# A change to a kernel

A Trainium2 kernel in Tile. Each change is traced through the code before it is run; then its result is given, and at the end why.

## The inputs

From the reference program:

~~~python
D_MODEL = 1024
BATCH = 1
SEQ = 256
DEPTH = 1
N_META = 16
GROUP_SIZE = 16
SSM_WIDTH = D_MODEL
N_GROUPS = SSM_WIDTH // GROUP_SIZE
STATE = 64
DT_MIN = 0.001
DT_MAX = 0.1
HEAD_DIM = 64
N_Q_HEADS = D_MODEL // HEAD_DIM
N_KV_HEADS = 2
GQA = N_Q_HEADS // N_KV_HEADS
Q_WIDTH = N_Q_HEADS * HEAD_DIM
KV_WIDTH = N_KV_HEADS * HEAD_DIM
WINDOW = 128
ATTN_BLOCK = 128
ROT_DIM = HEAD_DIM // 4
ROPE_THETA = 500000.0
IN_WIDTH = SSM_WIDTH + Q_WIDTH + 2 * KV_WIDTH + 2 * D_MODEL
N_EXPERTS = 32
TOP_K = 4
D_FF = D_MODEL
SWIGLU_LIMIT = 7.0
SWIGLU_ALPHA = 1.702
EXPERT_BLOCK = 128
RMS_EPS = 1e-5
NEG_INF = -1e30
kernel_name = "hybrid_s5_swa_moe_block"
~~~

The reference program's inputs, by name, type and shape:

~~~text
x: float32 [1, 256, 1024]
meta_tokens: float32 [16, 1024]
norm_mix: float32 [1, 1024]
w_in: float32 [1, 1024, 4352]
ssm_lam_re: float32 [1, 64, 64]
ssm_lam_im: float32 [1, 64, 64]
ssm_log_dt: float32 [1, 64]
ssm_b_re: float32 [1, 64, 64, 16]
ssm_b_im: float32 [1, 64, 64, 16]
ssm_c_re: float32 [1, 64, 16, 64]
ssm_c_im: float32 [1, 64, 16, 64]
ssm_d: float32 [1, 64, 16]
w_glu: float32 [1, 1024, 1024]
b_glu: float32 [1, 1024]
attn_sinks: float32 [1, 16]
w_br_ssm: float32 [1, 1024, 1024]
w_br_attn: float32 [1, 1024, 1024]
w_out: float32 [1, 1024, 1024]
norm_ffn: float32 [1, 1024]
w_router: float32 [1, 1024, 32]
b_router: float32 [1, 32]
w_gate_up: float32 [1, 32, 1024, 2048]
b_gate_up: float32 [1, 32, 2048]
w_down: float32 [1, 32, 1024, 1024]
b_down: float32 [1, 32, 1024]
norm_final: float32 [1024]
~~~

## The kernel

This version passes the check below. Parts that the changes do not touch are left out, as marked.

~~~python
import math
from contextlib import ExitStack
from itertools import chain
import numpy as np
import concourse.bass as bass
import concourse.tile as tile
from concourse import mybir
from concourse.bass import ds
from concourse._compat import with_exitstack
F32 = mybir.dt.float32
F32R = mybir.dt.float32r
BF = mybir.dt.bfloat16
I32 = mybir.dt.int32
U32 = mybir.dt.uint32
AF = mybir.ActivationFunctionType
OP = mybir.AluOpType
AX = mybir.AxisListType
D = 1024
NM = 16
NT = 256
L = NM + NT
E = 32
TS = 64
LIMIT = 7.0
ALPHA = 1.702
EPS = 1e-5
# ... lines 27 to 30 left out
BW = 8 * 2048
# ... lines 32 to 61 left out
class Ring:
    def __init__(self, eng):
        self.eng = eng
        self.todo, self.held, self.free, self.used = [], [], [], 0
    def add(self, parts):
        self.todo.append(parts)
    def slots(self, aps):
        new = [Slot(a) for a in aps]
        self.free += new
        self.pump()
        return new
    def pump(self):
        while self.free and len(self.held) < len(self.todo):
            sl = self.free.pop(0)
# ... lines 76 to 78 left out
    def get(self):
        sl = self.held[self.used]
        self.used += 1
        return sl.ap, sl
    def done(self, sl):
        if sl.keep:
            self.free.append(sl)
            self.pump()
    def retire(self, sl):
        sl.keep = False
        if sl in self.free:
            self.free.remove(sl)
    def idle(self, sl):
        return sl not in self.held[self.used:]
# ... lines 93 to 103 left out
def hybrid_block(ctx: ExitStack, tc: tile.TileContext, x, meta, norm_mix, w_in, lam_re, lam_im, log_dt,
                 b_re, b_im, c_re, c_im, d_skip, w_glu, b_glu, sinks, w_br_ssm, w_br_attn, w_out,
                 norm_ffn, w_router, b_router, w_gate_up, b_gate_up, w_down, b_down, norm_final,
                 consts, out, n_exp=E, dbg=None):
    nc = tc.nc
    ctx.enter_context(tc.manual_schedule())
    V, S, T, G = nc.vector, nc.scalar, nc.tensor, nc.gpsimd
    def pool(name, bufs=1, **kw):
# ... lines 112 to 115 left out
    def dump(name, t):
        if dbg is not None and name in dbg:
            nc.sync.dma_start(out=dbg[name], in_=t)
    _, cp = pool("consts")
    ctx.push(_)
    U_ = 2048
    NB = 5
    _, rp = pool("ring")
    ctx.push(_)
    r0 = Arena(rp, NB * U_, "r0")
    ring = Ring(nc.sync)
    _, dp = pool("scratch", space=bass.MemoryType.DRAM)
    ctx.push(_)
    ph, ps = pool("psum", space=bass.MemoryType.PSUM)
    def cols(src, c0, n=256):
# ... lines 131 to 135 left out
    for i in range(4):
        ring.add(cols(w_glu[0], 256 * i))
    for i in range(4):
        ring.add(cols(w_br_ssm[0], 256 * i))
    for i in range(4):
        parts = []
        for par in range(2):
            ap = w_br_attn[0][512 * par:512 * par + 512, 256 * i:256 * i + 256].rearrange("(c p) n -> p c n", p=64)
            parts.append((lambda t, par=par: t[64 * par:64 * par + 64].rearrange("p (k n) -> p k n", n=256), ap))
        ring.add(parts)
    for i in range(4):
        ring.add(cols(w_out[0], 256 * i))
    def gu_unit(e, k):
        return [(lambda t: t, w_gate_up[0, e, 128 * k:128 * k + 128, :])]
# ... lines 150 to 162 stand in the diff
    hS, pS = pool("state")
    hs, p_s = pool("ssm", side="right")
    warm = cp.tile([128, 1], F32, name="warm")
    G.memset(warm, 0.0)
    S.activation(warm, warm, AF.Exp)
    nhalf = cp.tile([128, 1], F32, name="nhalf")
    G.memset(nhalf, -0.5)
    xt = cp.tile([128, 2, D], F32, name="xt")
    xm = pS.tile([128, 8, 128], F32, tag="k0", name="xm").rearrange("p a b -> p (a b)")
    xs = x[0].rearrange("(t p) d -> p t d", p=128)
    nc.sync.dma_start(out=xt[:, 0], in_=xs[:, 0])
    nc.sync.dma_start(out=xm[:NM], in_=meta)
    nc.sync.dma_start(out=xt[:, 1], in_=xs[:, 1])
    ct = cp.tile([128, _CK], F32, name="ct")
    nc.sync.dma_start(out=ct, in_=consts[:, :_CK])
    rows = aA(8 * L, 128)
    for i, a in enumerate((norm_mix, d_skip.rearrange("l g h -> l (g h)"), norm_ffn, b_glu)):
        nc.sync.dma_start(out=rows[8 * i:8 * i + 8], in_=a.rearrange("l (k p) -> (l k) p", p=128))
    lamt = aA(8 * L + 128, 3, 128)[:32]
    G.dma_start(out=lamt[:, 0], in_=lam_re[0].rearrange("(j a) p -> j (a p)", a=2))
    G.dma_start(out=lamt[:, 1], in_=lam_im[0].rearrange("(j a) p -> j (a p)", a=2))
    ldt = p_s.tile([32, 2], F32, name="ldt")
    G.dma_start(out=ldt, in_=log_dt[0].rearrange("(j a) -> j a", a=2))
    cv, o = {}, 0
    for n, wd in _CONST:
        cv[n] = ct[:, o:o + wd] if o < _CK else None
# ... lines 189 to 195 stand in the diff
    for i, a in enumerate((b_re, b_im)):
        t = stf[:32, 2048 * i:2048 * i + 2048]
        nc.sync.dma_start(out=t, in_=a[0].rearrange("(j a) p h -> j (a p h)", a=2))
        raw.append(t)
    for i, a in enumerate((c_re, c_im)):
        t = stf[:32, 2048 * (i + 2):2048 * (i + 3)]
        for par in range(2):
# ... lines 203 to 209 stand in the diff
        r = cp.tile([128, 1], F32, tag="rstd", name="rstd", bufs=3)
        V.tensor_scalar(ms[:n], ms[:n], 1.0 / D, EPS, op0=OP.mult, op1=OP.add)
        G.tensor_tensor(r[:n], ms[:n], nhalf[:n], op=OP.pow)
        return r
    def bank(tag, name, bufs):
        return ps.tile([128, 512], F32, tag=tag, name=name, bufs=bufs)
    def mm_bank():
        return bank("mm", "pu", 2)
    def tr_bank():
        return bank("tr", "pt", 2)
    def bank2():
        return ps.tile([128, 2, 512], F32, tag="sc", name="sc", bufs=2)
    ssq = cp.tile([128, 4], F32, name="ssq")
# ... lines 223 to 233 left out
    pt = tr_bank()
# ... lines 235 to 237 left out
    nmix, dsk, nffn, bglu = (vecs[:, 8 * i:8 * i + 8] for i in range(4))
    V.tensor_scalar(bglu, bglu, 0.5, None, op0=OP.mult)
# ... lines 240 to 242 left out
    for k in range(8):
        pt = bank2()[:, 0] if k % 2 else mm_bank()
# ... lines 245 to 251 left out
    pt = tr_bank()
# ... lines 253 to 262 left out
    G.dma_start(out=snk, in_=bass.AP(tensor=sinks.tensor, offset=sinks.offset, ap=[[0, 128], [1, 16]]))
# ... lines 264 to 274 left out
    def unit():
        w, sl = ring.get()
        return w.rearrange("p (k n) -> p k n", n=256), sl
    def u_unit(i):
        w, sl = unit()
        for m2 in range(2):
            m = 2 * i + m2
            pu = mm_bank()
# ... lines 283 to 313 left out
        V.tensor_scalar(n, r, 1.4426950408889634, MAGIC, op0=OP.mult, op1=OP.add)
        V.tensor_scalar(n, n, MAGIC, None, op0=OP.subtract)
# ... lines 316 to 320 left out
        V.tensor_scalar(n, n, 127.0, 8388608.0, op0=OP.add, op1=OP.mult)
        V.tensor_copy(ni, n)
        V.scalar_tensor_tensor(dst, q, 1.0, ni.bitcast(F32), op0=OP.add, op1=OP.mult)
# ... lines 324 to 331 left out
    V.tensor_scalar(n_, n_, MAGIC, None, op0=OP.subtract)
    for c in (-6.28125, -1.9350051879882812e-3, -3.0199159819e-7):
        V.scalar_tensor_tensor(th, n_, c, th, op0=OP.mult, op1=OP.add)
    V.tensor_scalar(th, th, 0.5, None, op0=OP.mult)
    t2, sn, cs = tmp("t2"), tmp("sn"), tmp("cs")
    V.tensor_tensor(t2, th, th, op=OP.mult)
    def poly(q, cf):
        V.tensor_scalar(q, t2, cf[0], None, op0=OP.mult)
# ... lines 340 to 343 left out
    V.scalar_tensor_tensor(sn, sn, 1.0, th, op0=OP.add, op1=OP.mult)
    poly(cs, [(-1.0) ** i / fc(2 * i) for i in range(7, 0, -1)])
    V.tensor_scalar(cs, cs, 1.0, None, op0=OP.add)
# ... lines 347 to 350 left out
    V.scalar_tensor_tensor(q_, sn, 2.0, cs, op0=OP.mult, op1=OP.mult)
# ... lines 352 to 356 left out
        V.tensor_tensor(dr, ar, br, op=OP.mult)
        V.tensor_tensor(t1, ai, bi, op=OP.mult)
        V.tensor_tensor(di, ar, bi, op=OP.mult)
        V.tensor_tensor(dr, dr, t1, op=OP.subtract)
        V.tensor_tensor(t2, ai, br, op=OP.mult)
        V.tensor_tensor(di, di, t2, op=OP.add)
# ... lines 363 to 369 left out
    V.tensor_scalar(nr, ar, 1.0, None, op0=OP.subtract)
    V.tensor_tensor(den, lam[:, 0], lam[:, 0], op=OP.mult)
    V.tensor_tensor(q_, lam[:, 1], lam[:, 1], op=OP.mult)
    V.tensor_tensor(den, den, q_, op=OP.add)
# ... lines 374 to 376 left out
    V.tensor_tensor(fr, fr, q_, op=OP.add)
    V.tensor_tensor(fr, fr, den, op=OP.mult)
    V.tensor_tensor(fi, ai, lam[:, 0], op=OP.mult)
    V.tensor_tensor(q_, nr, lam[:, 1], op=OP.mult)
    V.tensor_tensor(fi, fi, q_, op=OP.subtract)
    V.tensor_tensor(fi, fi, den, op=OP.mult)
# ... lines 383 to 387 left out
    def state_weights(ch):
# ... lines 389 to 392 left out
        pa = lambda ri: pw[:, ri, 0:8, js].rearrange("p k j -> p j k")[:, :, :, None].to_broadcast([128, 4, 8, 16])
# ... lines 394 to 399 left out
    V.tensor_tensor(t1, bct[2], bc16(ar), op=OP.mult)
    V.tensor_tensor(t2_, bct[3], bc16(ai), op=OP.mult)
    V.tensor_tensor(cc[:, 0, 1], t1, t2_, op=OP.subtract)
    V.tensor_tensor(t1, bct[2], bc16(ai), op=OP.mult)
    V.tensor_tensor(t2_, bct[3], bc16(ar), op=OP.mult)
# ... lines 405 to 422 left out
    w, sl = unit()
    kvT = aA(8 * L + 768, 2, L)
    for j in range(2):
        pu = mm_bank()
# ... lines 427 to 430 left out
    for j, dst in ((0, kt), (1, vt)):
        pt = mm_bank()
# ... lines 433 to 438 left out
    for j in range(32):
        c0 = 32 * (j % 4)
        for ri in range(2):
            T.matmul(pk[c0:c0 + 32, j // 4], bd[:, ri, j], cw[:, j, ri, 0],
                     start=(ri == 0), stop=(ri == 1), tile_position=(0, c0))
    for q in range(4):
        s = slice(32 * q, 32 * q + 32)
        V.tensor_tensor(k0[s, :, s], pk[s], cv["k0m"][s][:, None, :].to_broadcast([32, 8, 32]), op=OP.mult)
    def turned(ch):
        wb = WB.pop(ch)
        wbT = p_s.tile([128, 2, 4, 128], F32, tag="wbT", name="wbT", bufs=2)
        for ri in range(2):
            pt = ps.tile([128, 4, 128], F32, tag="tr", name="pt", bufs=2)
            for j in range(4):
                T.transpose(pt[:, j], wb[:, ri, j].rearrange("p k h -> p (k h)"), ident)
            S.activation(wbT[:, ri], pt, AF.Copy)
# ... lines 455 to 460 stand in the diff
            wbT[ch + 1] = turned(ch + 1)
        w = wbT.pop(ch)
        for j2 in range(2):
            pu = bank2()
            for j in (2 * j2, 2 * j2 + 1):
                for ri in range(2):
                    for par in range(2):
                        g = 2 * (4 * ch + j) + par
                        T.matmul(pu[64 * par:64 * par + 64, j % 2, NJ * ri:NJ * ri + NJ],
                                 w[:, ri, j, 64 * par:64 * par + 64],
                                 U[g // 16][:, g % 16], start=True, stop=True, tile_position=(0, 64 * par))
            j0 = 4 * ch + 2 * j2
# ... lines 473 to 478 stand in the diff
    V.tensor_scalar(a1[:, 1], pw[:, 1, 8], -1.0, None, op0=OP.mult)
    a8 = pS.tile([128, 32], F32, name="a8")
    V.tensor_copy(a8, pw[:, 0, 8])
    close(hs)
    hb, pB = pool("late", side="right")
    aB = Arena(pB, BW, "aB")
    ta, tb = aB(8192, 2, 32, 4), aB(8448, 2, 32, 4)
    rt = aB(8704, 4, 16, 8)
    def rotate(v, n, i, nh):
        c = rope[:n, i, 0][:, None, :].to_broadcast([n, nh, 8])
        s = rope[:n, i, 1][:, None, :].to_broadcast([n, nh, 8])
        x1, x2 = v[:, :, 0:8], v[:, :, 8:16]
        r = [rt[:n, a, :nh] for a in range(4)]
        for dst, a, b, op in ((r[0], x1, c, OP.mult), (r[1], x2, s, OP.mult), (r[2], x2, c, OP.mult),
                              (r[3], x1, s, OP.mult), (x1, r[0], r[1], OP.subtract), (x2, r[2], r[3], OP.add)):
            V.tensor_tensor(dst, a, b, op=op)
            yield
    def recur(b0, b1, side):
        for b in range(b0, b1):
            prev, cur = st[:, :, :, 4 * b - 4:4 * b], st[:, :, :, 4 * b:4 * b + 4]
            V.tensor_tensor(ta, prev, a8[:, None, :, None].to_broadcast([128, 2, 32, 4]), op=OP.mult)
            V.tensor_tensor(tb, prev, a1[:, :, :, None].to_broadcast([128, 2, 32, 4]), op=OP.mult)
            V.tensor_tensor(cur, cur, ta, op=OP.add)
            next(side, None)
            V.tensor_tensor(cur, cur, tb[:, ::-1], op=OP.add)
            next(side, None)
        for _ in side:
# ... lines 506 to 514 stand in the diff
    G.dma_start(out=wr, in_=w_router[0].rearrange("(k p) e -> p k e", p=128))
    k_rope = chain(*(rotate(kt[:n, i].rearrange("p (h f) -> p h f", f=64), n, i, 2) for i, n, c in spans))
    recur(1, 20, k_rope)
    for i in range(4):
        w, sl = unit()
        for t, n, c in spans[:2]:
            pu = mm_bank()
            for k in range(8):
                T.matmul(pu[:, :256], hnT[:, k, c:c + n], w[:, k], start=(k == 0), stop=(k == 7))
            S.activation(qt[:, t].rearrange("p (c a f) -> p c a f", c=8, a=2)[:, 4 * (i % 2):4 * (i % 2) + 4, i // 2],
                         pu[:, :256].rearrange("p (c f) -> p c f", f=64), AF.Copy)
        ring.done(sl)
# ... lines 527 to 531 left out
    def gate_steps(i0, i1):
        for i in range(i0, i1):
            w, sl = unit()
            for m2 in range(2):
                pu = mm_bank()
# ... lines 537 to 542 left out
    for _ in gate_steps(0, 4):
# ... lines 544 to 549 left out
    G.tensor_scalar(snk8, snk, 8.0, None, op0=OP.mult)
    kT = aB(15360, 2, L)
    G.memset(kT[64:, 0], 0.0)
    G.memset(kT[:64, 1], 0.0)
    pt = tr_bank()
    for i, n, c in ((1, 128, 0), (0, 128, 128), (2, NM, 256)):
        T.transpose(pt[:, c:c + n], kt[:n, i], ident[:n, :n])
    for par in range(2):
        S.activation(kT[64 * par:64 * par + 64, par], pt[64 * par:64 * par + 64, :L], AF.Copy)
    qT = aB(6144, 2, 8, 128)
    for i in range(2):
        for h in range(2):
            pt = tr_bank().rearrange("p (c n) -> p c n", c=4)
# ... lines 563 to 581 stand in the diff
        for mm in (m, m + 1):
            p = py[:, mm - m, :NT].rearrange("p (t i) -> p t i", t=2)
            T.matmul(p[:, 1], k0[:, mm], uT[:, mm, 1, PADJ + 8:], start=True, stop=False, skip_group_check=True)
# ... lines 585 to 590 left out
        yv = aB(8192 + 256 * (m % 4), 2, NT)
        g1 = aB(9216 + 256 * (m % 4), 2, NT)
# ... lines 593 to 606 left out
        for x_ in late:
            next(x_, None)
        late.append(gelu())
        next(late[-1])
    for _ in late[-1]:
        pass
    dump("zT", zT)
    close(hS)
# ... lines 615 to 621 stand in the diff
    steps = [(i, hg, par, c2) for i in (1, 0) for hg in range(2) for par in range(2) for c2 in range(2)]
    st_ = {}
    PT = [aB(8192 + 1536 * par, 4, 3, 128) for par in range(2)]
    def span(i):
        o0 = 128 if i == 0 else 0
        return o0, L - o0, ((1, 2) if i == 0 else (0, 1, 2))
    def scores(n):
        i, hg, par, c2 = steps[n]
        o0, nk, _ = span(i)
# ... lines 631 to 636 left out
    def maxima(n):
        i, hg, par, c2 = steps[n]
        o0, nk, _ = span(i)
# ... lines 640 to 645 left out
    def exps(n):
        o0, nk, _ = span(steps[n][0])
        sc, pe, sm = st_[n]
        pv = pe.rearrange("p c k n -> p c (k n)")
        for c in range(2):
            S.activation(pv[:, c, o0:L], sc[:, c, :nk], AF.Exp, bias=sm[:, 2, c:c + 1], scale=0.125,
                         accum_out=sm[:, 3, c:c + 1])
        S.activation(sm[:, 1], sm[:, 1], AF.Exp, scale=0.125)
    def normalise(n):
        o0 = span(steps[n][0])[0]
        _, pe, sm = st_[n]
# ... lines 657 to 661 left out
    def transposes(n):
        i, hg, par, c2 = steps[n]
        o0, _, kks = span(i)
        pe = st_.pop(n)[1]
        for c in range(2):
            pt = tr_bank()
# ... lines 668 to 675 left out
        for kk in kks:
# ... lines 677 to 682 left out
    wt, pus, act = {}, {}, {}
# ... lines 684 to 689 left out
    class Block:
        def __init__(self, kind, m):
            self.kind, self.m, self.i, self.h = kind, m, m // 2, m % 2
        def hi(self):
            w, sl = take((self.kind, self.i), self.h)
# ... lines 695 to 709 left out
        def mm(self):
            if self.kind == "out":
                if self.h == 0:
                    pus[self.i] = bank2()
                pu = pus[self.i]
# ... lines 715 to 735 left out
        def e1(self):
# ... lines 737 to 739 left out
            elif self.kind == "glu":
                self.x = pa.tile([128, NT], F32, tag="sg", name="sg", bufs=2)
                S.activation(self.x, self.pu, AF.Tanh, scale=0.25, bias=bglu[:, m:m + 1])
        def e2(self):
# ... lines 744 to 746 left out
            elif self.kind == "ssm":
                V.scalar_tensor_tensor(mT[:, m], gt[:, m], 1.0, self.pu, op0=OP.add, op1=OP.mult)
            elif self.kind == "attn":
                mx = pa.tile([128, NT], F32, tag="sg", name="mx", bufs=2)
                V.scalar_tensor_tensor(mx, gt[:, 8 + m], 1.0, self.pu, op0=OP.add, op1=OP.mult)
                V.scalar_tensor_tensor(mT[:, m], mT[:, m], 0.25, mx, op0=OP.mult, op1=OP.add)
# ... lines 753 to 766 stand in the diff
                V.tensor_tensor(lo[:, self.m], self.x, hi[:, self.m].bitcast(F32), op=OP.subtract)
        def turn_out(self):
            if self.kind == "out" and self.h:
# ... lines 770 to 782 stand in the diff
    cuts = {}
    for q in range(4):
        cuts.setdefault(q // 2, []).append(("n", 2 * q, hnT[:, 2 * q:2 * q + 2, NM:]))
# ... lines 786 to 794 stand in the diff
    blocks[1].hi()
    ring.slots([aB(12288, U_)])
    for n in range(B + 2):
        at = lambda d: blocks[n + d] if 0 <= n + d < B else None
# ... lines 799 to 818 left out
        for nm, k, src in cuts.get(n, []):
            V.tensor_tensor(act[nm][1][:, k:k + 2], src, act[nm][0][:, k:k + 2].bitcast(F32), op=OP.subtract)
# ... lines 821 to 827 left out
        if 0 <= n - 1 < N:
            transposes(n - 1)
        if at(-1):
# ... lines 831 to 851 stand in the diff
    V.tensor_scalar(ms, ms, 1.0 / D, EPS, op0=OP.mult, op1=OP.add)
    G.tensor_tensor(rs2, ms, nhalf.to_broadcast([128, 2]), op=OP.pow)
    lg = pa.tile([128, 2, E], F32, name="lg")
# ... lines 855 to 862 stand in the diff
        V.max(m8[:, t], lg[:, t])
    for t in range(2):
        V.max_index(i8[:, t], m8[:, t], lg[:, t])
# ... lines 866 to 872 stand in the diff
                        f8[:, t, 0:4, None].to_broadcast([128, 4, E]), op=OP.is_equal)
    for t in range(2):
        V.tensor_reduce(sel[:, t], oh[:, t].rearrange("p r e -> p e r"), axis=AX.X, op=OP.add)
    pl = tr_bank()
    T.matmul(pl[:, :E], cv["tri"], sel[:, 0], start=True, stop=True)
    T.matmul(pl[:, E:2 * E], cv["ones"], sel[:, 0], start=True, stop=False)
    T.matmul(pl[:, E:2 * E], cv["tri"], sel[:, 1], start=False, stop=True)
# ... lines 880 to 928 stand in the diff
                lhs = xk(k)
            else:
                lhs, rhs, fin = selr, b3, None
            for c, p_ in ((0, pg), (D, pu)):
                for hf in range(2):
                    T.matmul(p_[64 * hf:64 * hf + 64], lhs, rhs[:, c + 512 * hf:c + 512 * hf + 512],
                             start=(k == -1), stop=(k == 7), tile_position=(0, 64 * hf), skip_group_check=True)
            if fin:
                fin()
            if mid:
                mid(k)
        g = pm.tile([128, 512], F32, tag="gs", name="gs", bufs=2)
        s = pm.tile([128, 512], F32, tag="sgm", name="sgm", bufs=1)
        V.tensor_scalar(g, pg, LIMIT, None, op0=OP.min)
        S.activation(s, g, AF.Sigmoid, scale=ALPHA)
        V.tensor_tensor(g, g, s, op=OP.mult)
        V.tensor_scalar(s, pu, LIMIT, -LIMIT, op0=OP.min, op1=OP.max)
# ... lines 946 to 968 stand in the diff
                hf = 1 - pp if odd else pp
                T.matmul(py[64 * pp:64 * pp + 64], lhs, rhs[:, 512 * hf:512 * hf + 512],
# ... lines 971 to 1054 stand in the diff
            with tc.If(ce > TS):
                col = pm.tile([128, 4], F32, name="col")
                for t in range(2):
                    V.tensor_copy(col[:, t:t + 1], slot[:, t, ds(ei, 1)])
                    V.tensor_copy(col[:, 2 + t:3 + t], gate[:, t, ds(ei, 1)])
# ... lines 1060 to 1098 stand in the diff
_INS = ["x", "meta_tokens", "norm_mix", "w_in", "ssm_lam_re", "ssm_lam_im", "ssm_log_dt", "ssm_b_re", "ssm_b_im",
        "ssm_c_re", "ssm_c_im", "ssm_d", "w_glu", "b_glu", "attn_sinks", "w_br_ssm", "w_br_attn", "w_out",
        "norm_ffn", "w_router", "b_router", "w_gate_up", "b_gate_up", "w_down", "b_down", "norm_final"]
_OUTS = [((1, 256, 1024), "float32")]
def kernel(**inputs):
    import concourse.bacc as _bacc
    import concourse.tile as _tile
    from concourse.bass_utils import run_bass_kernel_spmd as _run
    nc = _bacc.Bacc("TRN2", target_bir_lowering=False, num_devices=1)
    arrays, args = {}, []
    for name in _INS + ["consts"]:
# ... lines 1110 to 1112 left out
        args.append(nc.dram_tensor(f"in_{name}_dram", a.shape, mybir.dt.from_np(a.dtype), kind="ExternalInput").ap())
    for i, (shape, dtype) in enumerate(_OUTS):
        dt = mybir.dt.from_np(np.dtype(dtype))
        args.append(nc.dram_tensor(f"out_{i}_dram", shape, dt, kind="ExternalOutput").ap())
# ... lines 1117 to 1120 left out
~~~

## The check

Each version is built for the chip and then run in the instruction-level simulator with its race detector on. The run must end, and the outputs must be finite and agree with the reference within bounds. A version can fail by a data race, a semaphore race, a deadlock, NaN or inf, wrong values, a read of memory that it has not written, or a refusal by the build. The simulator fills memory that was never written with NaN and refuses most reads of bytes that still belong to an earlier tile. Tile gives a tile its slot at its first write; tiles of one tag take their slots in the order in which the code first writes them, while other ready work may be reordered; a deadlock over slots is found when the kernel is built.

## Change 1, to the kernel above

~~~diff
--- before.py
+++ after.py
@@ -150,13 +150,17 @@
     def dn_unit(e, q):
         ap = w_down[0, e, 256 * q:256 * q + 256, :].rearrange("(c p) n -> p c n", p=128)
         return [(lambda t: t.rearrange("p (c n) -> p c n", c=2), ap)]
+    def dn_half(e, c):
+        return [(lambda t: t[:, :D], w_down[0, e, 128 * c:128 * c + 128, :])]
     for e in range(n_exp + 1):
         if e < n_exp:
             for k in range(8):
                 ring.add(gu_unit(e, k))
         if e:
-            for q in range(4):
+            for q in range(3 if e == n_exp else 4):
                 ring.add(dn_unit(e - 1, q))
+    for c in (6, 7):
+        ring.add(dn_half(n_exp - 1, c))
     _, pA = pool("mixer")
     ctx.push(_)
     aA = Arena(pA, AW, "aA")
@@ -189,7 +193,7 @@
         o += wd
     ident = cv["ident"]
     rope = cv["rope"].rearrange("p (t c f) -> p t c f", t=3, c=2)
-    ring.slots([r0(U_ * i, U_) for i in range(2)])
+    r0_slots = ring.slots([r0(U_ * i, U_) for i in range(2)])
     st = pS.tile([128, 2, 32, NJ], F32, name="st")
     stf = st.rearrange("p a b j -> p (a b j)")
     raw = []
@@ -203,7 +207,7 @@
             nc.sync.dma_start(out=t.rearrange("j (h a p) -> j h a p", h=16, a=2)[:, :, par],
                               in_=a[0].rearrange("(j a) h p -> j a h p", a=2)[:, par])
         raw.append(t)
-    ring.slots([r0(U_ * i, U_) for i in range(2, NB)])
+    r0_slots += ring.slots([r0(U_ * i, U_) for i in range(2, NB)])
     cw = pS.tile([128, 32, 2, 2, 32], F32, name="cw")
     cwf = cw.rearrange("p a b c d -> p (a b c d)")
     def rstd_of(ms, n):
@@ -455,6 +459,23 @@
         if ch + WBN < 8:
             WB[ch + WBN] = state_weights(ch + WBN)
         return wbT
+    bf = aA(8 * L + 768, 768)
+    bp = aA(8 * L + 1536, 1152).bitcast(BF).rearrange("p (c n) -> p c n", c=3)
+    b3 = cp.tile([96, 3 * D], BF, name="b3")
+    sel3 = cp.tile([96, E], BF, name="sel3")
+    bd3 = [dp.tile([3, E, n], BF, name=f"b3d{n}") for n in (2 * D, D)]
+    nc.sync.dma_start(out=bf[:, :512], in_=b_gate_up[0].rearrange("e (q n) -> (e q) n", q=4))
+    nc.sync.dma_start(out=bf[:, 512:], in_=b_down[0].rearrange("e (q n) -> (e q) n", q=4))
+    def bias_parts(q):
+        S.activation(sel3[32 * q:32 * q + 32], ident[:E, :E], AF.Copy)
+        S.activation(bp[:, q], bf, AF.Copy)
+        if q < 2:
+            V.tensor_tensor(bf, bf, bp[:, q], op=OP.subtract)
+            return
+        for d, c0, n in ((bd3[0], 0, 512), (bd3[1], 512, 256)):
+            nc.sync.dma_start(out=d.rearrange("c e (q n) -> (e q) c n", q=4), in_=bp[:, :, c0:c0 + n])
+        for d, c0, n in ((bd3[0], 0, 2 * D), (bd3[1], 2 * D, D)):
+            nc.sync.dma_start(out=b3[:, c0:c0 + n], in_=d.rearrange("c e n -> (c e) n"))
     wbT = {0: turned(0)}
     for ch in range(8):
         if ch < 7:
@@ -473,6 +494,8 @@
             S.activation(st[:, :, j0:j0 + 2], pu[:, :, :2 * NJ].rearrange("p j (r t) -> p r j t", r=2), AF.Copy)
         if ch == 1:
             load_U(3)
+        if ch > 4:
+            bias_parts(ch - 5)
     dump("s0", st)
     a1 = pS.tile([128, 2, 32], F32, name="a1")
     V.tensor_copy(a1[:, 0], pw[:, 1, 8])
@@ -506,9 +529,6 @@
             pass
     mk = aB(11264, 416)
     G.dma_start(out=mk, in_=consts[:, _CK:])
-    bf = aB(12288, 768)
-    G.dma_start(out=bf[:, :512], in_=b_gate_up[0].rearrange("e (q n) -> (e q) n", q=4))
-    G.dma_start(out=bf[:, 512:], in_=b_down[0].rearrange("e (q n) -> (e q) n", q=4))
     brt = cp.tile([128, E], F32, name="brt")
     G.dma_start(out=brt, in_=bass.AP(tensor=b_router.tensor, offset=b_router.offset, ap=[[0, 128], [1, E]]))
     wr = cp.tile([128, 8, E], F32, name="wr")
@@ -563,19 +583,6 @@
             for c in range(4):
                 T.transpose(pt[:, c], qt[:, i, 128 * (4 * h + c):128 * (4 * h + c) + 128], ident)
             S.activation(qT[:, i, 4 * h:4 * h + 4], pt, AF.Copy)
-    b3 = cp.tile([96, 3 * D], BF, name="b3")
-    sel3 = cp.tile([96, E], BF, name="sel3")
-    bp = aB(13056, 1152).bitcast(BF).rearrange("p (c n) -> p c n", c=3)
-    bd3 = [dp.tile([3, E, n], BF, name=f"b3d{n}") for n in (2 * D, D)]
-    for q in range(3):
-        S.activation(sel3[32 * q:32 * q + 32], ident[:E, :E], AF.Copy)
-        S.activation(bp[:, q], bf, AF.Copy)
-        if q < 2:
-            V.tensor_tensor(bf, bf, bp[:, q], op=OP.subtract)
-    for d, c0, n in ((bd3[0], 0, 512), (bd3[1], 512, 256)):
-        nc.sync.dma_start(out=d.rearrange("c e (q n) -> (e q) c n", q=4), in_=bp[:, :, c0:c0 + n])
-    for d, c0, n in ((bd3[0], 0, 2 * D), (bd3[1], 2 * D, D)):
-        nc.sync.dma_start(out=b3[:, c0:c0 + n], in_=d.rearrange("c e n -> (c e) n"))
     late = []
     for m in range(0, 8, 2):
         py = bank2()
@@ -615,7 +622,8 @@
     _, pK = pool("kept")
     ctx.push(_)
     ha, pa = pool("attn")
-    PE = [pa.tile([128, 2, 3, 128], F32, name=f"pe{i}") for i in range(2)]
+    late_ = pK.tile([128, U_], F32, name="late_")
+    PE = [late_[:, 768 * i:768 * i + 768].rearrange("p (c k n) -> p c k n", c=2, k=3) for i in range(2)]
     for t in PE:
         G.memset(t[:, :, 2, NM:], 0.0)
     aT = aA(8 * L + 768, 8, NT)
@@ -753,14 +761,15 @@
                 self.x = mT[:, m]
             elif self.kind == "out" and self.h:
                 cs_ = slice(256 * self.i, 256 * self.i + 256)
-                V.scalar_tensor_tensor(acc[:, :, cs_], pus[self.i][:, :, :256], 0.5, xt[:, :, cs_], op0=OP.mult, op1=OP.add)
+                V.scalar_tensor_tensor(xt[:, :, cs_], pus[self.i][:, :, :256], 0.5, xt[:, :, cs_], op0=OP.mult, op1=OP.add)
         def e3(self):
             if self.kind in ("glu", "attn"):
                 S.activation(act[{"glu": "s", "attn": "m"}[self.kind]][0][:, self.m], self.x, AF.Copy)
             elif self.kind == "out" and self.h:
                 cs_ = slice(256 * self.i, 256 * self.i + 256)
                 for t in range(2):
-                    S.activation(hn[:, t, cs_], acc[:, t, cs_], AF.Square, accum_out=sqp[:, t, self.i:self.i + 1])
+                    sq = pa.tile([128, NT], F32, tag="sg", name="sq", bufs=2)
+                    S.activation(sq, xt[:, t, cs_], AF.Square, accum_out=sqp[:, t, self.i:self.i + 1])
         def e4(self):
             if self.kind in ("glu", "attn"):
                 hi, lo = act[{"glu": "s", "attn": "m"}[self.kind]]
@@ -770,13 +779,13 @@
                 for k in (2 * self.i, 2 * self.i + 1):
                     pt = tr_bank()
                     for t in range(2):
-                        T.transpose(pt[:, 128 * t:128 * t + 128], acc[:, t, 128 * k:128 * k + 128], ident)
-                    S.activation(hT[:, k], pt[:, :NT], AF.Copy, scale=nffn[:, k:k + 1])
+                        T.transpose(pt[:, 128 * t:128 * t + 128], xt[:, t, 128 * k:128 * k + 128], ident)
+                    S.activation(hT[:, k % 2], pt[:, :NT], AF.Copy, scale=nffn[:, k:k + 1])
         def logits(self):
             if self.kind == "out" and self.h:
                 for k in (2 * self.i, 2 * self.i + 1):
                     for t in range(2):
-                        T.matmul(pl[t][:, :E], hT[:, k, 128 * t:128 * t + 128], wr[:, k], start=(k == 0), stop=(k == 7))
+                        T.matmul(pl[t][:, :E], hT[:, k % 2, 128 * t:128 * t + 128], wr[:, k], start=(k == 0), stop=(k == 7))
     blocks = ([Block("plain" if m < 2 else "gate", m) for m in range(8)]
               + [Block(kind, m) for kind in ("glu", "ssm", "attn", "out") for m in range(8)])
     B = len(blocks)
@@ -786,9 +795,7 @@
         cuts.setdefault(4 + q // 2, []).append(("z", 2 * q, zT[:, 2 * q:2 * q + 2]))
         cuts.setdefault(19 + q // 2, []).append(("a", 2 * q, aT[:, 2 * q:2 * q + 2]))
     names = {0: "n", 4: "z", 8: "s", 19: "a", 24: "m"}
-    acc = xt
-    hn = aA(0, 2, D)
-    hT = aB(0, 8, NT)
+    hT = aA(8 * L, 2, NT)
     sqp = pa.tile([128, 2, 4], F32, name="sqp")
     N = len(steps)
     blocks[0].hi()
@@ -831,21 +838,30 @@
             at(-1).turn_out()
         if at(-2):
             at(-2).logits()
+        if n == 8:
+            s_acc = ring.slots([aA(0, U_)])[0]
         if n == 17:
             dump("aT", aT)
+            s_y = ring.slots([late_])[0]
             ring.slots([aB(14336, U_), aB(4096, U_), aB(8192, U_), aB(10240, U_)])
         if n == 22:
             ring.slots([aA(8 * L + 768, U_)])
+        if n == 24:
+            ring.slots([aB(0, U_)])
         if n == 32:
             pl = [mm_bank(), mm_bank()]
         if n == 33:
             ring.slots([aB(2048, U_), aB(6144, U_)] + [pK.tile([128, U_], F32, tag="act", name="ws", bufs=4) for _ in range(2)])
-        if n == B:
-            ring.slots([pK.tile([128, U_], F32, tag="act", name="ws", bufs=4) for _ in range(2)])
+    xw = pK.tile([128, U_], F32, tag="act", name="xw", bufs=4)
+    xes = [xw[:, 1024 * i:1024 * i + 1024].rearrange("p (k n) -> p k n", k=8) for i in range(2)]
+    ring.retire(s_acc)
+    ring.retire(s_y)
+    acc = aA(0, 2, D)
+    ys = [late_[:, 1024 * i:1024 * i + 1024].rearrange("p (h n) -> p h n", h=2) for i in range(2)]
     gate = cp.tile([128, 2, E], F32, name="gate")
     sel = cp.tile([128, 2, E], F32, name="sel")
     slot = cp.tile([128, 2, E], F32, name="slot")
-    dump("h2", acc)
+    dump("h2", xt)
     ms = pa.tile([128, 2], F32, name="ms")
     rs2 = cp.tile([128, 2], F32, name="rs2")
     V.tensor_reduce(ms, sqp, axis=AX.X, op=OP.add)
@@ -855,8 +871,8 @@
     m8 = pa.tile([128, 2, 8], F32, name="m8")
     i8 = pa.tile([128, 2, 8], U32, name="i8")
     f8 = pa.tile([128, 2, 8], F32, name="f8")
-    sx = pa.tile([128, 2, 6], F32, name="sx")
-    oh = pa.tile([128, 2, 4, E], F32, name="oh")
+    sx = cp.tile([128, 2, 6], F32, name="sx")
+    oh = cp.tile([128, 2, 4, E], F32, name="oh")
     for t in range(2):
         V.scalar_tensor_tensor(lg[:, t], pl[t][:, :E], rs2[:, t:t + 1], brt, op0=OP.mult, op1=OP.add)
     for t in range(2):
@@ -866,7 +882,6 @@
     V.tensor_copy(f8, i8)
     V.tensor_scalar(sx[:, :, 4], m8[:, :, 0], -1.0, None, op0=OP.mult)
     for t in range(2):
-        S.activation(hn[:, t], acc[:, t], AF.Copy, scale=rs2[:, t:t + 1])
         S.activation(sx[:, t, 0:4], m8[:, t, 0:4], AF.Exp, bias=sx[:, t, 4:5], accum_out=sx[:, t, 5:6])
     for t in range(2):
         V.tensor_tensor(oh[:, t], cv["iota32"][:, None, :].to_broadcast([128, 4, E]),
@@ -880,49 +895,51 @@
     plv = pl[:, :2 * E].rearrange("p (t e) -> p t e", t=2)
     V.scalar_tensor_tensor(slot, plv, 1.0, sel, op0=OP.add, op1=OP.mult)
     V.tensor_scalar(slot, slot, 1.0, None, op0=OP.subtract)
-    V.reciprocal(sx[:, :, 5], sx[:, :, 5])
-    V.tensor_tensor(sx[:, :, 0:4], sx[:, :, 0:4], sx[:, :, 5, None].to_broadcast([128, 2, 4]), op=OP.mult)
-    for t in range(2):
-        V.tensor_tensor(oh[:, t], oh[:, t], sx[:, t, 0:4, None].to_broadcast([128, 4, E]), op=OP.mult)
-        V.tensor_reduce(gate[:, t], oh[:, t].rearrange("p r e -> p e r"), axis=AX.X, op=OP.add)
-    dump("gate", gate)
+    def gates():
+        V.reciprocal(sx[:, :, 5], sx[:, :, 5])
+        V.tensor_tensor(sx[:, :, 0:4], sx[:, :, 0:4], sx[:, :, 5, None].to_broadcast([128, 2, 4]), op=OP.mult)
+        for t in range(2):
+            V.tensor_tensor(oh[:, t], oh[:, t], sx[:, t, 0:4, None].to_broadcast([128, 4, E]), op=OP.mult)
+        for t in range(2):
+            V.tensor_reduce(gate[:, t], oh[:, t].rearrange("p r e -> p e r"), axis=AX.X, op=OP.add)
+        dump("gate", gate)
     dump("slot", slot)
     close(ha)
     close(ph)
     hm, pm = pool("moe")
     hp2, pq = pool("psum2", space=bass.MemoryType.PSUM)
-    xes = [aB(1024 * i, 8, 2 * TS) for i in range(2)]
-    def one_hot(dst, slotcol, base):
+    def bank(tag, name):
+        return pq.tile([128, 512], F32, tag=tag, name=name, bufs=2)
+    def one_hot(dst, col, scale):
         for t in range(2):
-            V.tensor_scalar(dst[:, t], cv["iota64"], float(base), slotcol(t), op0=OP.add, op1=OP.is_equal)
+            V.tensor_scalar(dst[:, t], cv["iota64"], col(t), scale(t), op0=OP.is_equal, op1=OP.mult)
+    rs_col = lambda t: rs2[:, t:t + 1]
     def gather(xe, oh, n):
-        for k in range(0, 8, 2):
-            pg = pq.tile([128, 2, 256], F32, tag="t", name="pg", bufs=2)
-            for kk in range(2):
+        w = 512 // n
+        for k0_ in range(0, 8, w):
+            pg = bank("t", "pg").rearrange("p (k n) -> p k n", k=w)
+            for k in range(k0_, k0_ + w):
                 for t in range(2):
-                    T.matmul(pg[:, kk, :n], hn[:, t, 128 * (k + kk):128 * (k + kk) + 128], oh[:, t],
-                             start=(t == 0), stop=(t == 1))
-            for kk in range(2):
-                S.activation(xe[:, k + kk, :n], pg[:, kk, :n], AF.Copy, scale=nffn[:, k + kk:k + kk + 1])
+                    T.matmul(pg[:, k - k0_], xt[:, t, 128 * k:128 * k + 128], oh[:, t], start=(t == 0), stop=(t == 1))
+                if k % 2 and k < k0_ + w - 1:
+                    yield
+            V.tensor_tensor(xe[:, k0_:k0_ + w], pg, nffn[:, k0_:k0_ + w, None].to_broadcast([128, w, n]), op=OP.mult)
             yield
-    def gates_T(gT, oh_a, oh_b, gc_a, gc_b):
+    def gates_T(gT, a, ga, b=None, gb=None):
         og = pm.tile([128, 2, 3, TS], F32, tag="og", name="og")
-        for t in range(2):
-            if oh_b is None:
-                V.tensor_scalar(og[:, t], oh_a[:, t][:, None, :].to_broadcast([128, 3, TS]), gc_a(t), None, op0=OP.mult)
-                V.memset(og[:, t, 1], 0.0)
-            else:
-                V.tensor_scalar(og[:, t, 0], oh_a[:, t], gc_a(t), None, op0=OP.mult)
-                V.tensor_scalar(og[:, t, 1], oh_b[:, t], gc_b(t), None, op0=OP.mult)
-                V.tensor_scalar(og[:, t, 2], oh_a[:, t], gc_a(t), None, op0=OP.mult)
-        pt = pq.tile([128, 2, 2, 128], F32, tag="t", name="pt", bufs=2)
+        one_hot(og[:, :, 0], a, ga)
+        one_hot(og[:, :, 2], a, ga)
+        if b is None:
+            V.memset(og[:, :, 1], 0.0)
+        else:
+            one_hot(og[:, :, 1], b, gb)
+        pt = bank("t", "pt").rearrange("p (h t n) -> p h t n", h=2, t=2)
         for hf in range(2):
             for t in range(2):
                 T.transpose(pt[:, hf, t], og[:, t].rearrange("p a s -> p (a s)")[:, 64 * hf:64 * hf + 128], ident)
         S.activation(gT, pt, AF.Copy)
-    def gate_up(xk, wk, selr, mid=None, evac=None):
-        pg = pq.tile([128, 512], F32, tag="g", name="pgt", bufs=2)
-        pu = pq.tile([128, 512], F32, tag="u", name="pup", bufs=2)
+    def gate_up(xk, wk, selr, mid=None):
+        pg, pu = bank("g", "pgt"), bank("u", "pup")
         for k in range(-1, 8):
             if k >= 0:
                 rhs, fin = wk(k)
@@ -946,23 +963,19 @@
         V.scalar_tensor_tensor(g, s, 1.0, g, op0=OP.add, op1=OP.mult)
         return g
     def hid_T(hid):
-        pt = pq.tile([128, 4, 128], F32, tag="t", name="pt", bufs=2)
+        pt = bank("t", "pt").rearrange("p (q n) -> p q n", q=4)
         for q in range(4):
             T.transpose(pt[:, q], hid[:, 128 * q:128 * q + 128], ident)
         hT_ = pm.tile([128, 4, 128], F32, tag="hT", name="hT", bufs=2)
         S.activation(hT_, pt, AF.Copy)
         return hT_
-    def down(hT_, wq, selr, y, odd):
-        py = pq.tile([128, 512], F32, tag="y", name="py", bufs=2)
+    def down(hT_, wc, selr, y, odd):
+        py = bank("y", "py")
         for c in range(-1, 8):
             fin = None
             if c >= 0:
-                if c % 2 == 0:
-                    w, f_ = wq(c // 2)
-                    w = w.rearrange("p (c n) -> p c n", c=2)
-                else:
-                    fin = f_
-                lhs, rhs = hT_[:, c % 4, 64 * (c // 4):64 * (c // 4) + 64], w[:, c % 2]
+                rhs, fin = wc(c)
+                lhs = hT_[:, c % 4, 64 * (c // 4):64 * (c // 4) + 64]
             else:
                 lhs, rhs = selr, b3[:, 2 * D:]
             for pp in range(2):
@@ -971,84 +984,125 @@
                          start=(c == -1), stop=(c == 7), tile_position=(0, 64 * pp), skip_group_check=True)
             if fin:
                 fin()
-        for pp in range(2):
-            hf = 1 - pp if odd else pp
-            r = slice(64 * pp, 64 * pp + 64)
-            S.activation(y[r, hf], py[r], AF.Copy)
-    def combine(gT, y):
-        for hf in range(2):
-            for t in range(2):
-                pc = pq.tile([128, 512], F32, tag="y", name="pc", bufs=2)
+        S.activation(y[:64, odd], py[:64], AF.Copy)
+        V.tensor_copy(y[64:, 1 - odd], py[64:])
+    started = []
+    def combine(gT, y, then=None):
+        for t in range(2):
+            for hf in range(2):
+                pc = bank("y", "pc")
                 T.matmul(pc, gT[:, hf, t], y[:, hf], start=True, stop=True)
-                a = acc[:, t, 512 * hf:512 * hf + 512]
-                V.tensor_tensor(a, a, pc, op=OP.add)
+                cs_ = slice(512 * hf, 512 * hf + 512)
+                V.tensor_tensor(acc[:, t, cs_], (acc if started else xt)[:, t, cs_], pc, op=OP.add)
+                if then:
+                    then(t, hf)
+        started.append(1)
     XE, GT, HID, Y = {}, {}, {}, {}
     selrow = lambda e: sel3[:, e:e + 1].to_broadcast([96, TS])
+    slot_col = lambda e: (lambda t: slot[:, t, e:e + 1])
+    gate_col = lambda e: (lambda t: gate[:, t, e:e + 1])
+    def gates_of(e0, n):
+        gT = pm.tile([128, 2, 2, 128], F32, tag="gT", name="gT", bufs=3)
+        gates_T(gT, *((slot_col(e0), gate_col(e0), slot_col(e0 + 1), gate_col(e0 + 1))[:2 * n]))
+        GT[e0] = gT
     def group(e0, n):
-        oh = pm.tile([128, 2, 2, TS], F32, tag="oh4", name="oh4", bufs=1)
-        for j in range(n):
-            one_hot(oh[:, :, j], lambda t, e=e0 + j: slot[:, t, e:e + 1], 0)
+        oh4 = pm.tile([128, 2, 2, TS], F32, tag="oh4", name="oh4", bufs=1)
         xe = xes[(e0 // 2) % 2]
         for j in range(n):
             XE[e0 + j] = xe[:, :, TS * j:TS * j + TS]
-        yield from gather(xe, oh[:, :, :n].rearrange("p t j s -> p t (j s)"), n * TS)
-        for j in range(0, n, 2):
-            e = e0 + j
-            gT = pm.tile([128, 2, 2, 128], F32, tag="gT", name="gT", bufs=4)
-            gc = lambda e: (lambda t: gate[:, t, e:e + 1])
-            gates_T(gT, oh[:, :, j], oh[:, :, j + 1] if j + 1 < n else None, gc(e), gc(e + 1))
-            GT[e] = gT
-            yield
+            one_hot(oh4[:, :, j], slot_col(e0 + j), rs_col)
+        yield from gather(xe[:, :, :n * TS], oh4[:, :, :n].rearrange("p t j s -> p t (j s)"), n * TS)
+        gates_of(e0, n)
+        yield
+    def first_group(n):
+        oh4 = pm.tile([128, 2, 2, TS], F32, tag="oh4", name="oh4", bufs=1)
+        for j in range(n):
+            XE[j] = xes[0][:, :, TS * j:TS * j + TS]
+            one_hot(oh4[:, :, j], slot_col(j), rs_col)
+            yield from gather(XE[j], oh4[:, :, j], TS)
+            if j == 0:
+                yield "first"
+                gates()
+        gates_of(0, n)
+        yield
     def ring_w(_):
         w, sl = ring.get()
         return w, lambda: ring.done(sl)
-    groups, e0 = {}, 0
-    while e0 < n_exp:
-        n = min(2, n_exp - e0)
-        groups[e0] = n
-        e0 += n
-    for _ in group(0, groups[0]):
+    def ring_d(last):
+        cur = {}
+        def wc(c):
+            if c % 2 == 0 or (last and c == 7):
+                cur["w"], cur["s"] = ring.get()
+            half = c % 2 if not (last and c == 7) else 0
+            fin = (lambda sl=cur["s"]: ring.done(sl)) if c % 2 or (last and c == 6) else None
+            return cur["w"][:, D * half:D * half + D], fin
+        return wc
+    groups = {e: min(2, n_exp - e) for e in range(0, n_exp, 2)}
+    pend = first_group(groups[0])
+    while next(pend) != "first":
         pass
-    pend = None
+    ov = out[0].rearrange("(t p) d -> p t d", p=128)
+    ssf = cp.tile([128, 2, 2], F32, name="ssf")
+    cnt = cp.tile([128, E], I32, name="cnt")
+    cmax = cp.tile([128, 1], F32, name="cmax")
+    imax = cp.tile([128, 1], I32, name="imax")
+    more = None
     for e in range(n_exp + 1):
         f = e - 1
         if e < n_exp:
-            nxt = [g for g in groups if g > e]
-            if nxt and pend is None and nxt[0] - e <= 1:
-                pend = group(nxt[0], groups[nxt[0]])
+            if e + 1 in groups:
+                pend = group(e + 1, groups[e + 1])
             def mid(k):
                 if k == 2 and f >= 0:
                     HID[f] = hid_T(HID[f])
                 if k == 4 and e >= 3 and e % 2:
                     combine(GT.pop(e - 3), Y.pop(e - 3))
-                if k in (0, 3, 5, 6, 7) and pend is not None:
+                if k in (0, 3, 5, 6, 7):
                     next(pend, None)
             HID[e] = gate_up(lambda k: XE[e][:, k], ring_w, selrow(e), mid)
+            if e == 0:
+                for _ in pend:
+                    pass
         else:
             HID[f] = hid_T(HID[f])
         if f >= 0:
             if f % 2 == 0:
-                Y[f] = pm.tile([128, 2, 512], F32, tag="ys", name="ys", bufs=2)
+                assert ring.idle(s_y) or f
+                Y[f] = ys[f // 2 % 2]
                 if f == n_exp - 1:
                     V.memset(Y[f], 0.0)
-            down(HID.pop(f), ring_w, selrow(f), Y[f - f % 2], f % 2)
-            if pend is not None and e < n_exp and e + 1 in groups:
-                for _ in pend:
-                    pass
-                pend = None
+            down(HID.pop(f), ring_d(f == n_exp - 1), selrow(f), Y[f - f % 2], f % 2)
+            for _ in pend if e % 2 else ():
+                pass
+        if e == min(n_exp, 8):
+            pl = bank("t", "pl")
+            T.matmul(pl[:, :E], cv["ones"], sel[:, 0], start=True, stop=False)
+            T.matmul(pl[:, :E], cv["ones"], sel[:, 1], start=False, stop=True)
+            V.tensor_copy(cnt, pl[:, :E])
+            V.tensor_reduce(cmax, pl[:, :E], axis=AX.X, op=OP.max)
+            V.tensor_copy(imax, cmax)
+            more = nc.values_load(imax[0:1, 0:1], min_val=0, max_val=NT)
+    spare = [sl.ap for sl in ring.free if sl not in r0_slots]
+    nfr = spare[0][0:1, :D]
+    nc.sync.dma_start(out=nfr, in_=norm_final.rearrange("(o d) -> o d", o=1))
+    nf = [bank("g", "nf"), bank("g", "nf")]
+    for hf in range(2):
+        T.matmul(nf[hf], cv["ones"][0:1], nfr[:, 512 * hf:512 * hf + 512], start=True, stop=True)
+    def final(t, hf):
+        sq = pm.tile([128, 512], F32, tag="gs", name="sq", bufs=2)
+        S.activation(sq, acc[:, t, 512 * hf:512 * hf + 512], AF.Square, scale=1.0 / 32, accum_out=ssf[:, t, hf:hf + 1])
+        if hf == 0:
+            return
+        r = cp.tile([128, 1], F32, tag="rstd", name="rstd", bufs=3)
+        V.tensor_scalar(ssf[:, t, 0:1], ssf[:, t, 0:1], EPS, ssf[:, t, 1:2], op0=OP.add, op1=OP.add)
+        G.tensor_tensor(r, ssf[:, t, 0:1], nhalf, op=OP.pow)
+        for h in range(2):
+            o = spare[1 + t][:, 512 * h:512 * h + 512]
+            V.scalar_tensor_tensor(o, acc[:, t, 512 * h:512 * h + 512], r, nf[h], op0=OP.mult, op1=OP.mult)
+            nc.sync.dma_start(out=ov[:, t, 512 * h:512 * h + 512], in_=o)
     for e in sorted(GT):
-        combine(GT.pop(e), Y.pop(e))
+        combine(GT.pop(e), Y.pop(e), final)
     dump("acc", acc)
-    cnt = pm.tile([128, E], I32, name="cnt")
-    cmax = pm.tile([128, 1], F32, name="cmax")
-    imax = pm.tile([128, 1], I32, name="imax")
-    pl = pq.tile([128, 512], F32, tag="t", name="pl", bufs=2)
-    T.matmul(pl[:, :E], cv["ones"], sel[:, 0], start=True, stop=False)
-    T.matmul(pl[:, :E], cv["ones"], sel[:, 1], start=False, stop=True)
-    V.tensor_copy(cnt, pl[:, :E])
-    V.tensor_reduce(cmax, pl[:, :E], axis=AX.X, op=OP.max)
-    V.tensor_copy(imax, cmax)
-    more = nc.values_load(imax[0:1, 0:1], min_val=0, max_val=NT)
     with tc.If(more > TS):
         with tc.For_i(0, E, 1) as ei:
             ce = nc.values_load(cnt[0:1, ds(ei, 1)], min_val=0, max_val=NT)
@@ -1060,39 +1114,32 @@
                 srow = pm.tile([96, TS], BF, name="srow")
                 V.tensor_copy(srow, sel3[:, ds(ei, 1)].to_broadcast([96, TS]))
                 for b in range(1, NT // TS):
-                    oh = pm.tile([128, 2, 2, TS], F32, tag="oh4", name="oh4", bufs=1)[:, :, 0]
-                    one_hot(oh, lambda t: col[:, t:t + 1], b * TS)
-                    xe = xes[0]
-                    for _ in gather(xe, oh, TS):
+                    V.tensor_scalar(col[:, 0:2], col[:, 0:2], float(TS), None, op0=OP.subtract)
+                    s_col, g_col = (lambda t: col[:, t:t + 1]), (lambda t: col[:, 2 + t:3 + t])
+                    oh4 = pm.tile([128, 2, 2, TS], F32, tag="oh4", name="oh4", bufs=1)[:, :, 0]
+                    one_hot(oh4, s_col, rs_col)
+                    xe = xes[0][:, :, :TS]
+                    for _ in gather(xe, oh4, TS):
                         pass
                     def wk(k):
                         w = r0(U_ * (k % NB), U_)
                         nc.sync.dma_start(out=w, in_=w_gate_up[0, ds(ei, 1), 128 * k:128 * k + 128, :].rearrange(
                             "a p n -> p (a n)"))
                         return w, None
-                    def wq(q):
-                        w = r0(U_ * (q % NB), U_)
-                        nc.sync.dma_start(out=w.rearrange("p (c n) -> p c n", c=2),
-                                          in_=w_down[0, ds(ei, 1), 256 * q:256 * q + 256, :].rearrange(
-                                              "a (c p) n -> p (a c) n", p=128))
+                    def wc(c):
+                        w = r0(U_ * (c % NB), D)
+                        nc.sync.dma_start(out=w, in_=w_down[0, ds(ei, 1), 128 * c:128 * c + 128, :].rearrange(
+                            "a p n -> p (a n)"))
                         return w, None
-                    gT = pm.tile([128, 2, 2, 128], F32, tag="gT", name="gT", bufs=4)
-                    gates_T(gT, oh, None, lambda t: col[:, 2 + t:3 + t], None)
-                    hid = gate_up(lambda k: xe[:, k, :TS], wk, srow)
-                    y = pm.tile([128, 2, 512], F32, tag="ys", name="ys", bufs=2)
-                    V.memset(y, 0.0)
-                    down(hid_T(hid), wq, srow, y, 0)
-                    combine(gT, y)
-    nf = r0(0, D)
-    S.dma_start(out=nf, in_=bass.AP(tensor=norm_final.tensor, offset=norm_final.offset, ap=[[0, 128], [1, D]]))
-    ov = out[0].rearrange("(t p) d -> p t d", p=128)
-    ssf = pm.tile([128, 2], F32, name="ssf")
-    for t in range(2):
-        sq = r0(U_ * (t + 1), D)
-        S.activation(sq, acc[:, t], AF.Square, accum_out=ssf[:, t:t + 1])
-        r = rstd_of(ssf[:, t:t + 1], 128)
-        V.scalar_tensor_tensor(sq, acc[:, t], r, nf, op0=OP.mult, op1=OP.mult)
-        nc.sync.dma_start(out=ov[:, t], in_=sq)
+                    gT = pm.tile([128, 2, 2, 128], F32, tag="gT", name="gT", bufs=3)
+                    gates_T(gT, s_col, g_col)
+                    hid = gate_up(lambda k: xe[:, k], wk, srow)
+                    V.memset(ys[0], 0.0)
+                    down(hid_T(hid), wc, srow, ys[0], 0)
+                    combine(gT, ys[0])
+        for t in range(2):
+            for hf in range(2):
+                final(t, hf)
     close(hp2)
     close(hm)
     close(hb)
~~~

### Trace

1. Hunks in order.
- h1: the last expert's final `dn_unit` becomes two `dn_half` units.
- h2, h3: the five `r0` slots are kept in `r0_slots`.
- h4, h5: the bias split moves into the state loop; `bf` is `aA(8L+768, 768)`, `bp` is `aA(8L+1536, 1152)`.
- h6, h7: the old bias code is removed.
- h8: `PE` becomes views of `late_` (pool `pK`).
- h9: the residual is updated in place in `xt`; `sq` uses tag "sg".
- h10, h11: `hT` is `aA(8L, 2, NT)`, indexed `k % 2`; `hn` is removed.
- h12: new slots `aA(0)`, `late_`, `aB(0)`; `xw` uses tag "act"; `acc = aA(0, 2, D)`; `ys` lie in `late_`.
- h13, h14: `sx` and `oh` move to `cp`; `gates()` is deferred.
- h15: `one_hot`, `gather`, `gates_T`, `down`, `combine` and the groups are rewritten; `final` and `nf` (tag "g") are new.
- h16: the overflow path is rewritten and followed by `final`.

2. Ring count. The last expert queues 3 + 2 = 5 units. `ring_d(True)` gets at c = 0, 2, 4, 6, 7 and releases at 1, 3, 5, 6, 7. For c = 6 and c = 7 `half` is 0, matching `t[:, :D]`. The counts agree.

3. Does `bf` land on live data? 8L = 2176, so `bf` is 2944..3712 and `bp` 3712..4864. `kvT = aA(8L+768, 2, L)` is 2944..3488. Its transposes into `kt`, `vt` (lines 430 to 438) are traced before the new DMA, so that is a tracked write-after-read on tile `aA`. `aT` (2944..4992) is written later. The placement of `kt`, `vt`, `qt` is left out. The old `bp` sat 768 after `bf` as well.

4. `bias_parts` runs at ch = 5, 6, 7 with q = 0, 1, 2. No cast occurs on the moved sync DMAs: fp32 to fp32, bf16 to bf16. The DRAM tiles `bd3` are written, then read, both traced.

5. `hT` at 2176..2688 covers `rows` and `lamt`, consumed at the start. Does `k % 2` lose data? At trip n, `at(-1).turn_out()` precedes `at(-2).logits()`. Block m = 1 turns at trip n+1 and is read at n+2, where `at(-1)` is m = 2 with h = 0 and writes nothing. m = 3 overwrites at n+3, after the read.

6. New slots. `aA(0, U_)` at n = 8, `late_` at n = 17 and `aB(0, U_)` at n = 24 depend on the last reads of earlier occupants, in lines left out. With N = 16 steps, `transposes(n - 1)` ends at n = 16, before `late_` is handed over at 17. Tag "act" gets two `ws` plus `xw`, one fewer than before.

7. Can a retired slot still hold weights when reused? `retire` only stops refills. `s_y` is guarded by `assert ring.idle(s_y) or f`. After n = 17 the ring has 5 + 1 + 1 + 1 + 4 = 12 visible slots, and 18 after n = 33. At the retire, all mixer units are consumed, so held units are at most the first 18 or so expert units: gu0 (8), gu1 (8), dn0. `s_y` was refilled before the four n = 33 slots were added, so its unit lies within the first 14, consumed before `down(0)` at e = 1. The assertion holds. `acc` is first written at e = 3, k = 4, after 8+8+4+8+4 = 32 gets, so `s_acc` is long idle.

8. Gather values. `one_hot` gives `(iota64 == slot) * rs2`, two fp32 pointer scalars. The product with `xt` equals the old `hn` gather. For n = 128, w = 4, two banks; for n = 64, w = 8, one bank. Each k group runs start and stop back to back on its own columns. The Trainium skill, PSUM — Partial Sum Buffer, states that a first matmul clears bits, not data, so finished groups survive until the `V.tensor_tensor` read.

9. Yields against tag "t" (bufs 2). In `group`, the yields are: k = 1, evacuation, k = 5, evacuation, gates. `mid` fires k = 0 (pg A half done), k = 2 (`hid_T` takes the second slot and is copied), k = 3 (A finished), k = 5, 6, 7. At most two tiles are live. `first_group`: expert 0 is fully gathered before "first". At e = 0, `mid(0)` runs `gates()` and starts expert 1, finished at k = 6, gates at k = 7. `gate` is written before `gates_of(0)` reads it. At even e > 0, `next(pend, None)` hits an exhausted generator harmlessly.

10. Is `xes[0]` overwritten early? `group(2)` at e = 1 writes `xes[1]`. `group(4)` at e = 3 writes `xes[0]`, last read by gate_up(1). Safe in trace order.

11. `gT` with bufs 3. GT[0] is made at e = 0, GT[2] at e = 1. At e = 3, k = 4 consumes GT[0] and k = 7 makes GT[4]. Two are live at most.

12. `ys`. Y[0] = `ys[0]` is combined at e = 3, k = 4; Y[4] rewrites it at e = 5. In `down`, odd = 0 writes `y[:64,0]`, `y[64:,1]`; odd = 1 writes the other two, matching the old `hf`. ScalarE reads `py[:64]` while VectorE reads `py[64:]`. The same skill page measures different quadrants of one bank as clean, and partitions 0–63 and 64–127 share no quadrant.

13. `combine`. The first call reads `xt` and writes all four parts of `acc`; `started` is set afterwards. The last in-loop combine is e = 31, popping GT[28]; only GT[30] remains, so `final` runs once per part.

14. `final`. Scale 1/32 squared is 1/1024, the mean. `ssf[:,t,0] + EPS + ssf[:,t,1]` is then raised to -0.5. t = 0 finishes both halves before hf = 1 normalises. `nf` broadcasts `norm_final` through a K = 1 matmul of `ones[0:1]`; one PSUM input per instruction. `spare` excludes `r0`, which the overflow path writes; all slots are free by then, so three exist.

15. Overflow path with `nf` live. `nf = [bank("g", "nf"), bank("g", "nf")]` takes both slots of tag "g" (`bufs=2`). Both are written by matmuls before `tc.If(more > TS)`. Inside the If, `gate_up` runs `bank("g", "pgt")`, a third tile of tag "g". Is either `nf` released by then? The last lines of the If run `final(t, hf)`, and it reads `nf[h]` for h = 0 and 1, after the `For_i`. That read also needs `acc` from `combine(gT, ys[0])`, which needs `down`, which needs `pgt`. So `pgt` waits for a slot released only after `final`, and `final` waits on `pgt`. The indentation places `for t in range(2): ... final` inside the outer If, after the loop; placement outside would give the same cycle. Both branches are traced whatever `more` is, so the build meets this regardless of data.

16. Remaining. PSUM tags t, g, u, y at two banks each total eight, so no spare bank exists for a third "g". The overflow subtract of `TS` per b matches `iota64` with slot − 64b.

17. Weighing. The main path closes on steps 2 to 14, with step 6 resting partly on unseen lines. Step 15 is a slot cycle on tag "g", independent of schedule and data, and slot deadlocks are found at build, ahead of any simulated fault. The forecast is a deadlock found when the kernel is built.

Verdict before the run: it deadlocks (chance of passing: 12 in 100).

### Result

The version deadlocked.

~~~text
DeadlockException: Deadlock detected!
Tile pgt_7055 (needed by I-6986, BassTileLoopBlock from kernel.py::1107) is waiting for a slot of tag 'g' of pool 'psum2' (bufs=2); all of that tag's slots are held by nf_6947, nf_6948.
If the tiles on a line above must be live at the same time, raise bufs= for their tag or give some of them another tag.
  line 1164, in kernel: with _tile.TileContext(nc) as tc:
~~~

## Trying a fix

Step 15 found this fault: `nf_6947` and `nf_6948` are its two `nf` banks, holding both slots (bufs=2) of tag 'g' in `psum2`, and `pgt_7055` is its third tile inside the loop. A repair must end the PSUM reads of `nf` before `tc.If(more > TS)`.

~~~diff
--- before.py
+++ after.py
@@ -1086,7 +1086,9 @@
     nfr = spare[0][0:1, :D]
     nc.sync.dma_start(out=nfr, in_=norm_final.rearrange("(o d) -> o d", o=1))
-    nf = [bank("g", "nf"), bank("g", "nf")]
+    nfs = spare[0][:, D:2 * D]
     for hf in range(2):
-        T.matmul(nf[hf], cv["ones"][0:1], nfr[:, 512 * hf:512 * hf + 512], start=True, stop=True)
+        nf = bank("g", "nf")
+        T.matmul(nf, cv["ones"][0:1], nfr[:, 512 * hf:512 * hf + 512], start=True, stop=True)
+        S.activation(nfs[:, 512 * hf:512 * hf + 512], nf, AF.Copy)
     def final(t, hf):
         sq = pm.tile([128, 512], F32, tag="gs", name="sq", bufs=2)
@@ -1099,5 +1101,5 @@
         for h in range(2):
             o = spare[1 + t][:, 512 * h:512 * h + 512]
-            V.scalar_tensor_tensor(o, acc[:, t, 512 * h:512 * h + 512], r, nf[h], op0=OP.mult, op1=OP.mult)
+            V.scalar_tensor_tensor(o, acc[:, t, 512 * h:512 * h + 512], r, nfs[:, 512 * h:512 * h + 512], op0=OP.mult, op1=OP.mult)
             nc.sync.dma_start(out=ov[:, t, 512 * h:512 * h + 512], in_=o)
     for e in sorted(GT):
~~~

Each `nf` bank is last read by its copy, before the If, so both 'g' slots are free for `pgt`. The copy fills columns 1024 to 2047 of `spare[0]`, apart from `nfr`, and needs no new space; the overflow path writes, among others, `r0`, `xw`, `late_`, `acc`, `spare[1]` and `spare[2]`, but not this slot. The values are unchanged. The remaining risk is a fault that the deadlock hid, in the left-out arena lines or in the second write of `out`. Chance of passing: 82 in 100.

The patched version passed the check.

The run confirms that with `nf` copied to SBUF the deadlock is gone and nothing behind it fails this check; the patched version was not run on a chip. The patch cures the fault for the check and keeps the change, except that `final` reads the norm row from SBUF, which costs two copies. "A repair must end the PSUM reads of `nf` before `tc.If(more > TS)`" is too strict: a second pair of banks, filled after the `For_i`, would also do.

## Why change 1 failed

A tag has `bufs` slots, and a tile keeps its slot at least until its last access, write or read, is done; the rule comes from the code and the build's message. A tile written before the loop and read after it therefore takes one slot away from everything inside.

The kernel before the change had the same `pgt` in its loop, but its `nf = r0(0, D)` lay in SBUF and held no "g" slot.

On a chip. The build stops while the instructions are being ordered, so no program exists and nothing reaches a chip.

The trace in hindsight. Step 15 decided it, by the real cause. Step 7's "32 gets" before the first write of `acc` leaves out the five of `gate_up(3)` at k = 0 to 4, which come before `mid(4)`, so there are 37; its conclusion stands. Step 1 mislabels: it numbers sixteen hunks where the diff has eighteen, and it puts `gates()` under h13 and h14 although the fifteenth hunk defines it; the argument does not depend on this. Steps 3, 6 and 7 rested on left-out lines or on assumed ring occupancy. The patched version differs from the failing one only in the `nf` handling, so its pass settles those doubts for the checker, not for the chip. The trace named no second fault, and the run showed none.

To carry over. When a pooled tile is written ahead of a loop or If and must be read after it, count the tiles of that tag live across the block: if they hold all `bufs` slots, a new tile of that tag inside cannot get one.
